# A change to a kernel

A Trainium2 kernel in raw Bass. Each change is traced through the code before it is run; then its result is given, and at the end why.

## The inputs

From the reference program:

~~~python
D_MODEL = 1024
BATCH = 1
SEQ = 512
DEPTH = 2
GRID_W = 64
CTX_LEN = 256
EPS = 1e-6
POOL_WINDOWS = (2, 4, 8, 16)
POOL_GROUPS = len(POOL_WINDOWS)
POOL_GROUP_DIM = D_MODEL // 8
POOL_WIDTH = POOL_GROUPS * POOL_GROUP_DIM
SGU_HEADS = 4
SGU_HEAD_DIM = D_MODEL // 8
SGU_WIDTH = SGU_HEADS * SGU_HEAD_DIM
CHUNK = 128
AB_IN = 2 * POOL_WIDTH + 3 * SGU_WIDTH
AB_MIX = POOL_WIDTH + SGU_WIDTH
FNET_HEADS = 4
FNET_HEAD_DIM = D_MODEL // 8
FNET_WIDTH = FNET_HEADS * FNET_HEAD_DIM
MLA_HEADS = 8
QK_NOPE = 64
QK_ROPE = 32
V_DIM = 64
Q_LORA = D_MODEL // 4
KV_LORA = D_MODEL // 8
MLA_WIDTH = MLA_HEADS * V_DIM
CD_IN = 2 * FNET_WIDTH + Q_LORA + KV_LORA + QK_ROPE + MLA_WIDTH
CD_MIX = FNET_WIDTH + MLA_WIDTH
ROPE_AXIS = QK_ROPE // 2
ROPE_BASE = 10000.0
Q_BLOCK = 128
ALPHA = (2 * DEPTH) ** 0.25
BETA = (8 * DEPTH) ** -0.25
N_EVEN = (DEPTH + 1) // 2
N_ODD = DEPTH // 2
CHUNK_2 = 64
HEAD_DIM = 64
N_HEADS_TOTAL = D_MODEL // HEAD_DIM
N_HEADS_B = N_HEADS_TOTAL // 4
def setup_inputs(seed=0):
    out = dict(first_inputs(seed))
    for name, value in second_inputs(seed + 1).items():
        if name != "x":
            out[name + "_2"] = value
    return out
def setup_inputs(seed=0):
    import zlib
    import numpy as np
    out = dict(_drawn_inputs(seed))
    spreads = {}
    factors = {'ctx': 8.0,
     'c_ctx': 5.279,
     'ab_b_mod': 8.0,
     'ab_pool_scale': 8.0,
     'ab_sgu_b': 8.0,
     'cd_b_mod': 8.0,
     'cd_q_norm': 8.0,
     'cd_kv_norm': 8.0,
     'cd_w_q_up': 6.632,
     'diff_lambda_k1_2': 8.0,
     'rel_bias_2': 2.681}
    for name, (base, spread) in spreads.items():
        noise = np.random.default_rng([zlib.crc32(name.encode()), seed]).standard_normal(out[name].shape)
        drawn = base * np.exp(spread * noise) if base else spread * noise
        out[name] = __import__('jax').numpy.asarray(drawn.astype(out[name].dtype))
    for name, factor in factors.items():
        out[name] = (out[name] * factor).astype(out[name].dtype)
    return out
~~~

## The kernel

This version passes the check below. Parts that the changes do not touch are left out, as marked.

~~~python
from contextlib import ExitStack
import math
import numpy as np
import concourse.bass as bass
from concourse import mybir
F32 = mybir.dt.float32
F32R = mybir.dt.float32r
ACT = mybir.ActivationFunctionType
ALU = mybir.AluOpType
AX = mybir.AxisListType
P = 128
D = 1024
KT = D // P
L = 512
LC = 256
LA = L + LC
NT = L // P
NC = LC // P
BANK = 512
# ... lines 20 to 23 left out
HALO = 8
# ... lines 25 to 30 left out
CW = 256
# ... lines 32 to 46 left out
CD_PIECES = {n: divmod(i, 4) for i, n in enumerate((4, 6, 7, 8, 10, 12, 14, 15, 21, 22, 23, 24, 26, 27, 28, 30))}
LATE_MOD = [("ab_w_mod", c0) for c0 in range(2 * D, 3 * D, CW)] + [("cd_w_mod", c0) for c0 in range(0, 3 * D, CW)]
# ... lines 49 to 51 left out
MOD_FIRST = (0, 4, 1, 5, 2, 6, 3, 7)
# ... lines 53 to 58 left out
for _i, _ch in enumerate((1, 2, 3, 4, 5, 8, 9)):
# ... lines 60 to 74 left out
    def mark(self, event):
        self.count += self.step
        self.values[event] = self.count
        return self.sem, self.step
# ... lines 79 to 87 left out
class Ring:
    def __init__(self, slots):
        self.slots, self.at = list(slots), 0
    def take(self):
        self.at += 1
        return self.slots[(self.at - 1) % len(self.slots)]
    def take_pair(self):
        if self.at % 2:
# ... lines 96 to 99 left out
def weight_plan():
# ... lines 101 to 104 left out
    for ch in (6, 0, 7, 1, 2, 3, 4, 5, 8, 9):
        add(("ab_in", ch), "ab_w_in", 0, "cols", ch * CW, CW, True)
    for c in range(4):
        add(("ab_out", c), "ab_w_out", 0, "rows", 256 * c, 2, True)
    for ch, (c0, n) in enumerate(CD_CHUNKS):
# ... lines 110 to 112 left out
    for c in range(4):
        add(("cd", c), "cd_w_out", 0, "rows", 256 * c, 2, True)
    for layer in range(DEPTH):
        for f in (1, 2):
            if f == 2:
                for c, (_, pieces) in enumerate(MIX_CHUNKS):
                    add(("mix_in", layer, c), "w_in_2", layer, "pieces", pieces, CW, True)
                for c in range(4):
                    add((("mix", layer), c), "w_out_2", layer, "rows", 256 * c, 2, True)
            for c in range(FF // CW):
                add(("gate", f, layer, c), f"ffn{f}_w_gate_2", layer, "cols", c * CW, CW, True)
                add(("up", f, layer, c), f"ffn{f}_w_up_2", layer, "cols", c * CW, CW, True)
            for c in (*range(FT // 2 - 3), FT // 2 - 2, FT // 2 - 1, FT // 2 - 3):
                add((("ffn", f, layer), c), f"ffn{f}_w_down_2", layer, "rows", 256 * c, 2, True)
    return plan, number
def mix_order():
# ... lines 129 to 131 left out
    def run(step, needs, *work):
        order.append(step)
        at = due(needs)
        for engine, us, event in work:
            free[engine] = at = max(free[engine], at) + us
            at += 0.15
            if event:
                made[event] = at
# ... lines 140 to 143 left out
    def step_of(stream):
# ... lines 145 to 163 left out
        if kind == "band_scores":
            return [("A", h // 2)] + [("at", i - 2)] * (i > 1), [("pe", 0.22 * n, None), ("dve", 2 * dve(n * P) + 0.1 * (n > 2), None),
                                                                ("act", act(n * P, 0.3), ("ae", i))]
        if kind == "band_turn":
            return [("ae", i)], [("pe", 0.112 * n, ("at", i)), ("act", act(n * P), ("ap", i))]
# ... lines 169 to 196 left out
    def dense():
        made[MIX_CHUNKS[0][0]], made[MIX_CHUNKS[1][0]], made["w", 2], made["w", 3] = -10.0, 2.0, 0.0, 4.0
        for c in range(2, len(MIX_CHUNKS)):
            name, j = MIX_CHUNKS[c][0]
            yield ("chunk", c), [], [("act", 1.95, None), ("dve", 2.35, ("w", c + 1))]
            if name == "V":
                for t in range(NT):
                    yield ("project_v", c, t), [("w", c)], [("pe", 2.9, None), ("act", act(CW), ("v", j, t))]
# ... lines 205 to 230 left out
    while product or any(heads) or any(streams):
        now = free["pe"]
        choices = [(due(h[1]), n, "source", n) for n, h in enumerate(heads) if h]
        choices += [(due(step_of(s)[0]), 10 + n, "stream", n) for n, s in enumerate(streams) if s]
# ... lines 235 to 251 left out
PLAN, CHUNK = weight_plan()
# ... lines 253 to 256 left out
def build(nc, A, out):
    ctx = ExitStack()
    names = [0]
    def sb(scope, name, shape, dt=F32):
        names[0] += 1
        return scope.enter_context(nc.sbuf_tensor(f"{name}_{names[0]}", shape, dt))
    with ctx:
        signals = []
        def signal(name, step=1):
            signals.append(Signal(ctx.enter_context(nc.semaphore(name)), step))
            return signals[-1]
        vecs_landed, ident_landed = signal("vectors_landed", 16), signal("ident_landed", 16)
        x_landed, ctx_landed = [signal(f"x_landed_{i}", 16) for i in range(NT)], signal("ctx_landed", 16)
        raw_landed = [signal(f"raw_landed_{i}", 16) for i in range(2)]
        mod_landed = [signal(f"mod_w_landed_{i}", 16) for i in range(8)]
        late_landed = [signal(f"late_mod_landed_{i}", 16) for i in range(3)]
        pool_w_landed, sgu_w_landed, sgu_b_landed = (signal(f"{n}_landed", 16) for n in ("pool_w", "sgu_w", "sgu_b"))
        pre_g_landed = signal("pre_g_landed", 16)
        count_landed, post_g_landed = signal("inv_count_landed", 16), signal("post_g_landed", 16)
        g_row_landed, b_row_landed = signal("g_row_landed", 16), signal("b_row_landed", 16)
        dft_d_landed, dft_l_landed, mla_landed = (signal(f"{n}_landed", 16) for n in ("dft_d", "dft_l", "mla"))
        band_landed, stick_landed = signal("band_bias_landed", 16), signal("stick_consts_landed", 16)
        lam_landed, dist_landed = signal("lambda_consts_landed", 16), signal("distances_landed", 16)
        stored = signal("stored", 16)
        psum_full = signal("psum_full")
        w_hi_made, silu_c_made, mod_row_made = signal("w_hi_made"), signal("silu_c_made"), signal("mod_row_made")
        scaled_act, h_hi_made, ab_kept = signal("scaled_by_act"), signal("h_hi_made"), signal("ab_kept")
        gb_silu, gate_row_made, normed = signal("gb_silu_made"), signal("gate_row_made"), signal("normed")
        cd_kept, squared, f_cs_made = signal("cd_kept"), signal("squared"), signal("f_cs_made")
        v_made, k_made, q_made, keys_shared = (signal(n) for n in ("v_made", "k_made", "q_made", "keys_shared"))
        exp_made, probs_turned = signal("exp_made"), signal("probs_turned_by_act")
        silu_made, ff_hi_made, mix_kept = signal("silu_made"), signal("ff_hi_made"), signal("mix_kept")
        lam_exp, stick_copied, stick_step = signal("lambda_exp_made"), signal("stick_copied"), signal("stick_step_act")
        attn_kept = signal("attention_kept_by_act")
        ln_put = signal("ln_put")
        swap_zeroed, slots_zeroed, q_turned = signal("rope_swap_zeroed"), signal("zero_rows_made"), signal("q_rope_put")
        mod_sum_made, silu_zeroed = signal("mod_sum_made"), signal("silu_zeroed")
        cols_made, mod_made, w_lo_made = signal("cols_made"), signal("mod_made"), signal("w_lo_made")
        scale_made, part_made, h_lo_made = signal("one_plus_scale_made"), signal("scaled_by_dve"), signal("h_lo_made")
        sgu_w_turned, diag_made, v_stats = signal("sgu_w_turned"), signal("gate_diag_made"), signal("v_stats_made")
        v_normed, u_gated_made, mixed = signal("v_normed"), signal("u_gated_made"), signal("mixed")
        biased, residual, kept_dve = signal("variance_biased"), signal("residual_step"), signal("latent_kept_by_dve")
        rope_step, maxed, turned_dve = signal("rope_step"), signal("row_max_made"), signal("probs_turned_by_dve")
        summed, gated, ff_lo_made = signal("reciprocal_made"), signal("up_gated"), signal("ff_lo_made")
        stick_dve = signal("stick_step_dve")
        attn_put, lam_made, weighed = signal("attention_put"), signal("lambda_made"), signal("maps_weighed")
        biased_in, ob_step = signal("scores_biased"), signal("subln_step")
        pool_biased = signal("mean_biased_by_pool")
        consts_set, zeroed, pooled = signal("consts_set"), signal("pool_in_zeroed"), signal("pooled")
        rsqrt_made, ln_made, masked, stick_cut = (signal(n) for n in ("rsqrt_made", "ln_made", "band_masked", "stick_masked"))
        bank_of, freed = {}, {}
        psum = ctx.enter_context(nc.psum_tensor("psum", [P, 8 * BANK], F32))
        def bank(b, n=BANK, off=0):
            return psum[:, b * BANK + off:b * BANK + off + n]
        def full(event, n=BANK, off=0):
            return bank(bank_of.get(event, 0), n, off)
        def rows(event, p0, p1, n=BANK, off=0):
            b = bank_of.get(event, 0)
            return psum[p0:p1, b * BANK + off:b * BANK + off + n]
        raw = [sb(ctx, "raw", [P, 2048]) for _ in range(2)]
# ... lines 317 to 328 left out
        work = [sb(ctx, "work", [P, BANK]) for _ in range(3)]
# ... lines 330 to 351 left out
        mod_row = [sb(first, "mod_row", [96, CW]) for _ in range(2)]
# ... lines 353 to 355 left out
        mod_w = [sb(mod_scope, "mod_w", [P, KT, CW]) for _ in range(8)]
# ... lines 357 to 360 left out
        late_sums = sb(sums_scope, "late_mod_w", [P, KT, CW])
# ... lines 362 to 366 left out
        v_norm = sb(ab, "v_norm", [P, 6, BANK])
# ... lines 368 to 370 left out
        late_w = [t[:, 0:3, :].rearrange("p a b -> p (a b)")[:, 0:KT * CW].rearrange("p (k n) -> p k n", n=CW) for t in (u_gated, silu_ga)]
# ... lines 372 to 455 left out
        def shape_of(c):
            _, _, kind, _, n, _ = PLAN[c]
            return (2, D) if kind == "rows" else (4 if kind == "fnet" else KT, n)
# ... lines 459 to 466 left out
        def weights(key):
            nk, n = shape_of(CHUNK[key])
            return [t[:, 0:nk * n].rearrange("p (k n) -> p k n", k=nk) for t in split_tiles(key)]
        def split_tiles(key):
            i = slot_of[key]
            if i < 2:
                return w_split[i]
            if key[0] == "ab_out":
                return ab_spare[i - 2]
            if key[0] == "cd":
                return cd_spare[i - 2]
            if key[0][0] == "mix":
                return mix_spare[i - 2]
            return [t[:, 4 * i - 8:4 * i - 4, :].rearrange("p k n -> p (k n)") for t in (ff_hi, ff_lo)]
# ... lines 481 to 487 left out
        def rows_of(hd):
            return slice(32 * ROPE_AT[hd % 4], 32 * ROPE_AT[hd % 4] + 32)
        def v_place(ch, t):
            return CW * (t % 2) if ch == 6 else 0
        def mod_turn_of(n):
            return MOD_FIRST.index(n) if n < 8 else n
# ... lines 494 to 504 left out
        work_number = {event: i for i, event in enumerate(work_order)}
# ... lines 506 to 526 left out
        def sync_program(sp):
            loaded = [0]
            def raws_to(end):
                while loaded[0] < min(end + 1, len(PLAN)):
                    c = loaded[0]
                    name, layer, kind, c0, n, _ = PLAN[c]
                    nk, width = shape_of(c)
                    if kind == "rows":
                        src = A[name][layer][c0:c0 + 2 * P, :]
                    elif kind == "pieces":
                        src = A[name][layer][:, c0[-1][0]:c0[-1][0] + c0[-1][1]]
                    else:
                        src = A[name][layer][:, c0:c0 + n]
                    dst = raw[c % 2][:, 0:nk * width].rearrange("p (k n) -> p k n", k=nk)
                    if c > 1:
                        before = key_of[c - 2]
                        if before[0] == "mod":
                            sp.wait_ge(*psum_full["modp", before[1]])
                        else:
                            sp.wait_ge(*w_lo_made[before])
                    if kind == "pieces" and len(c0) == 2:
                        first_piece = A[name][layer][:, c0[0][0]:c0[0][0] + P]
                        sp.dma_start(dst[:, :, 0:P], first_piece.rearrange("(k p) n -> p k n", p=P)).then_inc(*raw_landed[c % 2].mark(("first", c)))
                        dst = dst[:, :, P:CW]
                    sp.dma_start(dst, src.rearrange("(k p) n -> p k n", p=P)).then_inc(*raw_landed[c % 2].mark(c))
                    loaded[0] += 1
            def mod_chunk(w, c0):
                return A[w][0][:, c0:c0 + CW].rearrange("(k p) n -> p k n", p=P)
            for name, k in VECS:
                src = A[name]
                while len(src.shape) > 1:
                    src = src.rearrange("a b -> (a b)") if len(src.shape) == 2 else src.rearrange("a b c -> (a b c)")
                sp.dma_start(vec_rows[VOFF[name]:VOFF[name] + k, :], src.rearrange("(k p) -> k p", p=P)).then_inc(*vecs_landed.mark(name))
# ... lines 560 to 569 stand in the diff
                before = m - 1 if m > 12 else m - 3
                sp.wait_ge(*psum_full["modp", 8 + before if m > 2 else 7])
                w, c0 = LATE_MOD[m]
                sp.dma_start(late_w[s], mod_chunk(w, c0)).then_inc(*late_landed[s].mark(m))
            def inv_count(g):
                sp.wait_ge(*(pooled[g - 1] if g else psum_full["modp", 8 + 11]))
                sp.dma_start(inv_cnt[:, :], A["k_inv_count"][g].partition_broadcast(P)).then_inc(*count_landed.mark(g))
            raws_to(3)
            for m in range(3):
                late(m)
# ... lines 580 to 584 left out
            raws_to(4)
# ... lines 586 to 588 left out
            raws_to(5)
            for m in range(8, 12):
                late(m)
            raws_to(6)
            inv_count(0)
            late(12)
            raws_to(7)
# ... lines 596 to 598 left out
            raws_to(8)
# ... lines 600 to 602 left out
            raws_to(9)
            raws_to(CHUNK["ab_out", 0] + 2)
# ... lines 605 to 607 left out
            raws_to(CHUNK["cd_in", 0] + 5)
# ... lines 609 to 614 left out
            for i in range(4):
                if i == 2:
                    raws_to(CHUNK["cd_in", 0] + 6)
                at = rows_of(i)
                for k in range(2):
                    sp.dma_start(q_turn[:, k, :, ROPE_AT[i], :], q_heads[k][:, i::4, NOPE:QK]).then_inc(*mla_landed.mark("q_rope"))
                sp.dma_start(rope_c[at, :], A["k_rope_cos"][NOPE:QK, :]).then_inc(*mla_landed.mark("rope"))
                sp.dma_start(rope_s[at, :], A["k_rope_sin"][NOPE:QK, :]).then_inc(*mla_landed.mark("rope"))
                sp.dma_start(swap[at, at], A["k_rope_swap"][NOPE:QK, NOPE:QK]).then_inc(*mla_landed.mark("rope"))
            raws_to(CHUNK["cd_in", 0] + 6)
# ... lines 625 to 628 left out
            raws_to(CHUNK["cd", 0] + 5)
# ... lines 630 to 642 left out
            for layer in range(DEPTH):
                for s in (("ffn", 1, layer), ("mix", layer), ("ffn", 2, layer)):
                    begin = CHUNK["mix_in", layer, 0] if s[0] == "mix" else CHUNK["gate", s[1], layer, 0]
                    if s[0] == "ffn":
                        raws_to(begin + 4)
                        sp.wait_ge(*residual["scaled", before or "cd", NT - 1])
                        gains(s, layer)
                    if s[0] == "mix":
                        raws_to(begin + 3)
# ... lines 652 to 658 left out
                        raws_to(begin + 4)
                        sp.dma_start(sub_g[:, :], A["diff_subln_g_2"][layer].partition_broadcast(P)).then_inc(*lam_landed.mark(layer))
                        for i, name in enumerate(("q1", "k1", "q2", "k2")):
                            sp.dma_start(lam[:, i, :], A[f"diff_lambda_{name}_2"][layer].partition_broadcast(P)).then_inc(*lam_landed.mark(layer))
                        raws_to(CHUNK[s, 3])
# ... lines 664 to 666 left out
            raws_to(len(PLAN))
# ... lines 668 to 671 left out
        def tensor_program(pe):
# ... lines 673 to 688 left out
            def begin(key):
                pe.wait_ge(*w_lo_made[key])
                return weights(key)
            def end(key):
                psum_full.values["used", key] = psum_full.count
            def project(event, w, j, n, hi, lo, off, width, ring):
                b = claim(ring.take(), event)
                for k in range(KT):
                    m = mm3(psum[0:n, b * BANK:b * BANK + width], w[0][:, k, j:j + n], w[1][:, k, j:j + n],
                            tokens(hi, k, off, width), tokens(lo, k, off, width), k == 0, k == KT - 1)
                done(m, event)
            def project_tokens(event, w, n, hi, lo, t, ring):
                b = claim(ring.take(), event)
                for k in range(KT):
                    m = mm3(bank(b, n), tokens(hi, k, t * P, P), tokens(lo, k, t * P, P), w[0][:, k, :], w[1][:, k, :],
                            k == 0, k == KT - 1)
                done(m, event)
            def mod_product(n, w, b=None):
                event = ("modp", n)
                b = claim(rot.take() if b is None else b, event)
                for k in range(KT):
                    p0 = 32 * (k % 3)
                    m = mm(psum[p0:p0 + 32, b * BANK:b * BANK + CW], silu_c[:, k, :], w[:, k, :], k < 3, k > KT - 4)
# ... lines 712 to 721 left out
            def turn(kind, t, src, banks=None):
                for h in range(2):
                    b = claim(banks[h] if banks else rot.take(), (kind, t, h))
                    for k in range(4):
                        m = pe.transpose(bank(b, P, k * P), src[:, (4 * h + k) * P:(4 * h + k + 1) * P], ident[:, :])
# ... lines 727 to 740 left out
            def down_part(s, nk, hi, lo, c, i, off, ready, opens):
                w = weights((s, c))
                for h in range(2):
# ... lines 744 to 746 left out
                    for kk in range(2):
                        k = 2 * c + kk
                        ready(i, k, h)
                        m = mm3(bank(b), tokens(hi, k, off, P), tokens(lo, k, off, P), w[0][:, kk, h * BANK:(h + 1) * BANK],
                                w[1][:, kk, h * BANK:(h + 1) * BANK], opens and kk == 0, False)
                return m
            def down(s, nk, hi, lo, ready, follow):
                chunks = nk // 2
                last = [chunks - TAIL + c for c in range(TAIL)]
                for c in range(chunks - TAIL):
                    begin((s, c))
                    for i in range(NT):
                        m = down_part(s, nk, hi, lo, c, i, i * P, ready, c == 0)
                    done(m, ("chunk", s, c))
                    end((s, c))
                for i in range(NT):
                    order = last if i or chunks == TAIL else [last[0], last[2], last[3], last[1]]
                    for n, c in enumerate(order):
                        if i == 0:
                            pe.wait_ge(*w_lo_made[s, c])
                        m = down_part(s, nk, hi, lo, c, i, i * P, ready, chunks == TAIL and n == 0)
# ... lines 768 to 777 left out
                rot.at = 0
# ... lines 779 to 783 left out
                    b = claim(6 + j, ("xs", p, j))
                    for t in range(NT):
                        if p == 0:
                            pe.wait_ge(*x_landed[t]["all"])
                        m = pe.transpose(bank(b, P, t * P), X[:, t, (2 * p + j) * P:(2 * p + j + 1) * P], ident[:, :])
                    done(m, ("xs", p, j))
            def first_mods(p):
                for n in (p, p + 4):
                    pe.wait_ge(*mod_landed[n][n])
                    mod_product(n, mod_w[n], 4 + n // 4)
                for n in (p, p + 4):
# ... lines 795 to 801 stand in the diff
                        bank_of["v", 6, t] = t // 2
# ... lines 803 to 809 stand in the diff
                        claim(2 + j, event)
                    for k in (2 * p, 2 * p + 1):
                        m = mm3(full(event), w[0][:, k, j * P:(j + 1) * P], w[1][:, k, j * P:(j + 1) * P], main_hi[:, k, :], main_lo[:, k, :],
                                k == 0, k == KT - 1)
                    if p == 3:
                        done(m, event)
            pe.wait_ge(*silu_c_made["c_ctx"])
            features(0)
            first_mods(0)
            features(1)
# ... lines 820 to 830 left out
            rot.at = 0
# ... lines 832 to 841 left out
            for step in AB_STEPS:
# ... lines 843 to 846 left out
                elif kind == "v":
                    _, ch, t = step
                    w = begin(("ab_in", ch)) if t == 0 else weights(("ab_in", ch))
# ... lines 850 to 854 left out
                    for k in range(KT):
                        m = mm3(bank(b, CW, v_place(ch, t)), tokens(h_hi, k, t * P, P), tokens(h_lo, k, t * P, P), w[0][:, k, :], w[1][:, k, :],
# ... lines 857 to 869 left out
                elif kind == "group":
                    _, ch, j, r = step
                    w = begin(("ab_in", ch)) if j == r == 0 else weights(("ab_in", ch))
# ... lines 873 to 877 left out
                elif kind == "end":
                    end(("ab_in", step[1]))
# ... lines 880 to 894 left out
            def out_part(s, c, i, off):
                w = weights(("ab_out", c))
                for h in range(2):
# ... lines 898 to 900 left out
                    for kk in range(2):
# ... lines 902 to 904 left out
                        m = mm3(bank(b), tokens(h_hi, k, off, P), tokens(h_lo, k, off, P), w[0][:, kk, h * BANK:(h + 1) * BANK],
                                w[1][:, kk, h * BANK:(h + 1) * BANK], k == 0, k == KT - 1)
# ... lines 907 to 918 left out
            for c in range(2):
                begin(("ab_out", c))
# ... lines 921 to 931 left out
            for i in range(NT):
                for c in (2, 3):
                    if i == 0:
                        begin(("ab_out", c))
# ... lines 936 to 952 left out
            rot.at = 0
# ... lines 954 to 972 left out
            for ch in range(8):
                w = begin(("cd_in", ch))
# ... lines 975 to 991 left out
            def rope(event, src):
                b = claim(rot.take(), event)
                done(mm(bank(b), swap[:, :], src, True, True), event)
# ... lines 995 to 1024 left out
            def pair_keys(p):
                for r, (off, n) in enumerate(RANGES):
# ... lines 1027 to 1035 left out
            for c in range(2):
                w = begin(("fnet", c))
# ... lines 1038 to 1047 left out
            for n in range(len(seq) + 2):
                if n < len(seq):
# ... lines 1050 to 1060 left out
                    for r, (off, width) in enumerate(RANGES):
# ... lines 1062 to 1074 left out
                if 0 <= n - 2 < len(seq):
# ... lines 1076 to 1081 left out
                    for k in range(6):
                        for p0 in (0, 64):
                            m = mm(psum[p0:p0 + 64, b * BANK:b * BANK + 64], probsT[(n - 2) % 2][:, k * P + p0:k * P + p0 + 64],
# ... lines 1085 to 1104 left out
            def first_groups(s, groups, to):
                for half_ in range(2):
                    pe.wait_ge(*h_lo_made["rt", s, 2 * half_ + 1, 1])
                    for n, (event, key, j) in enumerate(groups):
                        w = begin(key) if half_ == 0 and j == 0 else weights(key)
# ... lines 1110 to 1115 left out
            def ffn(f, layer, before, more):
# ... lines 1117 to 1119 left out
                for c in range(1, FF // CW):
                    for kind in ("gate", "up"):
                        w = begin((kind, f, layer, c))
# ... lines 1123 to 1129 left out
            def mixing(layer, before):
                s = ("mix", layer)
                proj, soft, stick = Ring([0, 1]), Ring([2, 3, 4]), Ring([5, 6, 7])
                first_groups(before, [(("feature", s, piece[0]), ("mix_in", layer, c), j)
                                      for c in range(2) for j, piece in enumerate(MIX_CHUNKS[c][1])], s)
                chunk = [None]
                def attend(v, h, t, b, pt):
                    for k in range(t + 1):
                        for p0 in (0, 64):
                            m = mm(psum[p0:p0 + 64, b * BANK:b * BANK + 64], pt[:, k * P + p0:k * P + p0 + 64], v[:, k, h * 64:(h + 1) * 64],
                                   k == 0, k == t)
                    return m
                def turn_probs(event, src, t):
                    b = claim(soft.take(), event)
                    for k in range(t + 1):
                        m = pe.transpose(bank(b, P, k * P), src[:, k * P:(k + 1) * P], ident[:, :])
# ... lines 1146 to 1151 left out
                for step in MIX_ORDER:
                    kind = step[0]
                    if kind == "chunk":
# ... lines 1155 to 1157 left out
                        begin(chunk[0])
                    elif kind == "project":
                        _, c, j, half_ = step
                        event, w = ("feature", s, MIX_CHUNKS[c][1][j][0], 0), weights(chunk[0])
# ... lines 1162 to 1167 left out
                    elif kind == "project_v":
                        _, c, t = step
                        project_tokens(("value", s, c, t), weights(chunk[0]), CW, h_hi, h_lo, t, proj)
# ... lines 1171 to 1179 left out
                    elif kind == "band_turn":
                        _, i, h, t = step
                        pe.wait_ge(*exp_made["a", s, i])
                        turn_probs(("at", s, i), band_slot(i), t)
# ... lines 1184 to 1210 left out
                    elif kind == "stick_scores":
                        h = step[1]
                        p0 = 64 * (h % 2)
                        for part, (tiles, o) in enumerate((((0,), 0), ((1, 3), 512), ((2,), 1024))):
# ... lines 1215 to 1232 left out
                    elif kind == "stick_values":
# ... lines 1234 to 1237 left out
                        pe.wait_ge(*stick_step["weights", s, h])
                        for kt in range(NT):
                            m = mm(psum[p0:p0 + 64, b * BANK + kt * P:(b + 1) * BANK], v_c[:, kt, h * 64:(h + 1) * 64],
# ... lines 1241 to 1244 left out
                    elif kind == "assemble_turn":
                        t = step[1]
                        for part, (k0, k1) in enumerate(((0, 3), (3, 5))):
# ... lines 1248 to 1256 left out
                    elif kind == "out":
                        _, t, c = step
                        if c == 0:
                            soft.slots, soft.at = ([2, 3, 4, 5, 6, 7], [4, 5, 6, 7], [6, 7], [0, 1])[t], 0
                        if t == 0:
                            pe.wait_ge(*w_lo_made[s, c])
# ... lines 1263 to 1271 left out
                rot.at = 0
# ... lines 1273 to 1278 left out
        def scalar_program(act):
# ... lines 1280 to 1290 left out
            def split_hi(key):
                c = CHUNK[key]
                nk, n = shape_of(c)
                act.wait_ge(*raw_landed[c % 2][c])
# ... lines 1295 to 1298 left out
                act.activation(split_tiles(key)[0][:, 0:nk * n], raw[c % 2][:, 0:nk * n], ACT.Copy).then_inc(*w_hi_made.mark(key))
            def split_at(c):
                if c < len(PLAN) and PLAN[c][5]:
                    split_hi(key_of[c])
            def split_piece(c, i):
                key = ("cd", c)
                if i == 0:
                    act.wait_ge(*raw_landed[CHUNK[key] % 2][CHUNK[key]])
                    act.wait_ge(*psum_full["used", ("fnet", c)] if c < 2 else psum_full["queries", HEADS // 2 - 1])
                at = slice(i * BANK, (i + 1) * BANK)
                act.activation(split_tiles(key)[0][:, at], raw[CHUNK[key] % 2][:, at], ACT.Copy).then_inc(*w_hi_made.mark((key, i)))
            def copy(o, event, src, kept, name=None, func=ACT.Copy, **kw):
                act.wait_ge(*psum_full[event])
                act.activation(o, src, func, **kw).then_inc(*kept.mark(name or event))
# ... lines 1313 to 1318 left out
            def mod_copy(n):
                i = mod_turn_of(n)
                if i > 1:
                    act.wait_ge(*psum_full["modt", i - 2 if i > 9 else MOD_FIRST[i - 2]])
                event = ("modp", n)
                copy(mod_row[i % 2][:, :], event, rows(event, 0, 96, CW), mod_row_made, n)
            def turn(kind, t, hi, off, scale, shift):
# ... lines 1326 to 1335 left out
                act.activation(tokens(hi, slice(0, 4), off, P), wv, ACT.Copy).then_inc(*h_hi_made.mark(event))
# ... lines 1337 to 1339 left out
                act.activation(tokens(hi, slice(4, 8), off, P), wv, ACT.Copy).then_inc(*h_hi_made.mark(event))
            def split_hi_of(event, o, src, ready):
                act.wait_ge(*ready)
                act.activation(o, src, ACT.Copy).then_inc(*h_hi_made.mark(event))
            def gate_copy(event, s, h):
                copy(gate_rows[:, s, h * BANK:(h + 1) * BANK], event, full(event), gate_row_made)
# ... lines 1346 to 1355 left out
            def turn_hi(s, t):
                for h in range(2):
                    event = ("rt", s, t, h)
                    act.wait_ge(*psum_full[event])
                    act.activation(main_hi[:, 4 * h:4 * h + 4, t * P:(t + 1) * P], full(event).rearrange("p (k n) -> p k n", k=4),
                                   ACT.Copy).then_inc(*h_hi_made.mark(event))
            def residual_square(s, t):
# ... lines 1363 to 1366 left out
                act.activation(wide[0][:, :], psum[:, 2 * t * BANK:(2 * t + 2) * BANK], ACT.Square, scale=D ** -0.5,
# ... lines 1368 to 1388 left out
            def features(p):
                event, k = ("xs", p, 0), 2 * p
                w = work_tile(event)
                act.wait_ge(*work_free(event))
                act.wait_ge(*scale_made["ab", p])
                act.wait_ge(*psum_full[event])
                act.activation(w[:, :], full(event), ACT.Identity, scale=scale1[:, k, 0:1], bias=mod_ab[:, k, 0:1]).then_inc(*scaled_act.mark(event))
                freed[event] = scaled_act[event]
                act.wait_ge(*scaled_act[event])
                act.activation(main_hi[:, k, :], w[:, :], ACT.Copy).then_inc(*h_hi_made.mark(event))
                event = ("xs", p, 1)
# ... lines 1400 to 1412 stand in the diff
                if kind == "turn":
                    t = step[1]
                    turn("xt", t, h_hi, t * P, scale1[:, :, 1], mod_ab[:, 0:8, 1])
                elif kind == "split":
                    split_at(CHUNK["ab_in", step[1]])
                elif kind == "mod":
                    mod_copy(step[1])
                elif kind == "gate":
                    gate_copy(step, step[1], step[2])
                elif kind in ("group", "made"):
                    _, ch, j, r = step
# ... lines 1424 to 1494 left out
            for hd in range(4):
# ... lines 1496 to 1499 left out
                if hd == 1:
                    act.wait_ge(*rope_step["rope", "kr"])
                    for i in range(4):
                        at = rows_of(i)
                        act.activation(kT[i][at, :], krT[at, :], ACT.Copy).then_inc(*keys_shared.mark(i))
# ... lines 1505 to 1508 left out
            def pair_keys(p):
                if p > 1:
                    act.wait_ge(*psum_full["scores", 2 * p - 3, NT - 1, 0])
                for r, (off, n) in enumerate(RANGES):
                    event = ("keys", p, r)
                    for hd in (2 * p, 2 * p + 1):
                        p0 = 64 * (hd % 2)
                        copy(kT[hd % 4][p0:p0 + NOPE, off:off + n], event, rows(event, p0, p0 + NOPE, n), k_made, (hd, r))
                    freed[event] = k_made[hd, r]
            def pair_queries(p):
                event = ("queries", p)
                for hd in (2 * p, 2 * p + 1):
                    p0 = 64 * (hd % 2)
                    copy(qT[hd % 4][p0:p0 + NOPE, :], event, rows(event, p0, p0 + NOPE), q_made, ("head", hd))
# ... lines 1523 to 1533 left out
            for n in range(len(seq) + 2):
                if n < len(seq):
# ... lines 1536 to 1540 left out
                    act.activation(probs[n % 2][:, :], psum[:, b * BANK:b * BANK + LA], ACT.Exp, bias=stat("mla", n, 1, 2), scale=SC,
# ... lines 1542 to 1544 left out
                if 0 <= n - 1 < len(seq):
# ... lines 1546 to 1548 left out
                    copy(probsT[(n - 1) % 2][:, 0:BANK], event, full(event), probs_turned, ("mla", *seq[n - 1]))
# ... lines 1550 to 1561 left out
            def first_groups(before, sinks, split_after):
                for half_ in range(2):
                    for n, sink in enumerate(sinks):
# ... lines 1565 to 1571 left out
            def ffn(f, layer, before, more):
# ... lines 1573 to 1582 left out
                def up(k, half_, off, n):
                    event = ("up", s, k, half_)
                    act.wait_ge(*gated[event])
                    act.activation(ff_hi[:, k, off:off + n], work[used.index((k, half_)) % 3][:, 0:n], ACT.Copy).then_inc(*ff_hi_made.mark(event))
# ... lines 1587 to 1589 left out
                for c in range(1, FF // CW):
# ... lines 1591 to 1598 left out
            def mixing(layer, before):
# ... lines 1600 to 1606 left out
                for step in MIX_ORDER:
# ... lines 1608 to 1629 left out
                    elif kind == "band_turn":
                        _, i, h, t = step
                        event = ("at", s, i)
# ... lines 1633 to 1652 left out
                    elif kind == "stick_scores":
# ... lines 1654 to 1656 left out
                        for part, (o, n) in enumerate(((0, 512), (512, 512), (1024, 256))):
# ... lines 1658 to 1666 left out
                    elif kind == "stick_exp":
# ... lines 1668 to 1670 left out
                        act.activation(z[:, :], z[:, :], ACT.Exp).then_inc(*stick_step.mark(("weights", s, h)))
                    elif kind == "stick_values":
# ... lines 1673 to 1675 left out
                        copy(q_c[p0:p0 + 64, h // 2, :], event, rows(event, p0, p0 + 64), stick_step, ("values", s, h))
                    elif kind == "stick_split":
# ... lines 1678 to 1680 left out
                        for i in range(3):
                            act.activation(main_hi[:, 5 + i, :], q_c[:, i, :], ACT.Copy).then_inc(*h_hi_made.mark(("stick", s, i)))
                        split_at(CHUNK[s, 2])
                        split_at(CHUNK[s, 3])
                    elif kind == "assemble_turn":
                        t = step[1]
                        for part, (k0, k1) in enumerate(((0, 3), (3, 5))):
# ... lines 1688 to 1703 left out
        def vector_program(dve):
            def split_lo(key):
                c = CHUNK[key]
                nk, n = shape_of(c)
                hi, lo = split_tiles(key)
                dve.wait_ge(*w_hi_made[key])
                dve.tensor_tensor(lo[:, 0:nk * n], raw[c % 2][:, 0:nk * n], hi[:, 0:nk * n].bitcast(F32),
                                  ALU.subtract).then_inc(*w_lo_made.mark(key))
            def split_at(c):
                if c < len(PLAN) and PLAN[c][5]:
                    split_lo(key_of[c])
            def split_piece(c, i):
                key = ("cd", c)
                hi, lo = split_tiles(key)
                at = slice(i * BANK, (i + 1) * BANK)
                dve.wait_ge(*w_hi_made[key, i])
                dve.tensor_tensor(lo[:, at], raw[CHUNK[key] % 2][:, at], hi[:, at].bitcast(F32),
                                  ALU.subtract).then_inc(*w_lo_made.mark(key if i == 3 else (key, i)))
            def split_lo_of(event, o, src, hi):
                dve.wait_ge(*h_hi_made[event])
                dve.tensor_tensor(o, src, hi.bitcast(F32), ALU.subtract).then_inc(*h_lo_made.mark(event))
# ... lines 1725 to 1743 left out
            def turn(kind, t, hi, lo, off, scale, shift):
# ... lines 1745 to 1753 left out
                for h in range(2):
                    event = (kind, t, h)
                    ks = slice(4 * h, 4 * h + 4)
                    split_lo_of(event, tokens(lo, ks, off, P), work_tile(event)[:, :].rearrange("p (k n) -> p k n", k=4), tokens(hi, ks, off, P))
# ... lines 1758 to 1762 left out
            def layer_norm(s, t, tile, grow, g_row):
                event, y = ("y", s, t), psum[:, 2 * t * BANK:(2 * t + 2) * BANK]
# ... lines 1765 to 1772 left out
                for h in range(2):
                    w, sl = work_tile(("lnw", s, t, h)), slice(h * BANK, (h + 1) * BANK)
# ... lines 1775 to 1781 left out
                for h in range(2):
                    m = dve.bn_stats(stat("ln", i, 6 * h, 6 * h + 6), tile[:, h * BANK:(h + 1) * BANK])
# ... lines 1784 to 1788 left out
                if s == "cd":
# ... lines 1790 to 1792 left out
                    dve.scalar_tensor_tensor(out=tile, in0=tile, scalar=stat("ln", i, 12, 13), in1=g_row[:, :], op0=ALU.subtract,
# ... lines 1794 to 1808 left out
            def turn_lo(s, t):
                for h in range(2):
                    event = ("rt", s, t, h)
                    ks, at = slice(4 * h, 4 * h + 4), slice(t * P, (t + 1) * P)
                    split_lo_of(event, main_lo[:, ks, at], full(event).rearrange("p (k n) -> p k n", k=4), main_hi[:, ks, at])
                    freed[event] = h_lo_made[event]
            def residual_add(s, t):
                event, y, w = ("y", s, t), psum[:, 2 * t * BANK:(2 * t + 2) * BANK], wide[0]
# ... lines 1817 to 1841 left out
                        split_at(first_chunk + chunks + 1)
            def features(p):
                for n in (p, p + 4):
                    mod_turn(n)
                dve.wait_ge(*mod_made[p + 4])
                dve.tensor_scalar(scale1[:, 2 * p:2 * p + 2, :], mod_ab[:, 8 + 2 * p:10 + 2 * p, :], 1.0, None, ALU.add).then_inc(*scale_made.mark(("ab", p)))
                event, k = ("xs", p, 1), 2 * p + 1
                w = work_tile(event)
                dve.wait_ge(*work_free(event))
                dve.wait_ge(*psum_full[event])
# ... lines 1852 to 1865 stand in the diff
                heads = [4 * t + hd for hd in range(4)]
                places = [full(("v", 6 + hd // 2, t), P, hd % 2 * P + v_place(6 + hd // 2, t)) for hd in range(4)]
                dve.wait_ge(*psum_full["v", 7, t])
                for i, ps in zip(heads, places):
                    m = dve.bn_stats(stat("v", i, 0, 6), ps)
                m.then_inc(*v_stats.mark((t, 0)))
                dve.wait_ge(*v_stats[t, 0])
                for i in heads:
                    m = dve.bn_aggr(stat("v", i, 6, 8), stat("v", i, 0, 6))
                m.then_inc(*v_stats.mark((t, 1)))
# ... lines 1876 to 1878 left out
                for hd, i, ps in zip(range(4), heads, places):
                    m = dve.tensor_scalar(v_norm[:, t, hd * P:(hd + 1) * P], ps, stat("v", i, 6, 7), stat("v", i, 8, 9), ALU.subtract, ALU.mult)
# ... lines 1881 to 1883 left out
            for step in AB_STEPS:
# ... lines 1885 to 1890 left out
                elif kind == "split":
                    split_at(CHUNK["ab_in", step[1]])
# ... lines 1893 to 1937 left out
            for n, event in enumerate(AB_MID):
# ... lines 1939 to 2047 left out
            def pair_ropes(p):
                if p > 1:
                    dve.wait_ge(*psum_full["scores", 2 * p - 3, NT - 1, 0])
                for hd in (2 * p, 2 * p + 1):
                    at = rows_of(hd)
                    dve.tensor_copy(qT[hd % 4][at, :], q_rope[at, hd // 4, :]).then_inc(*q_turned.mark(hd))
# ... lines 2054 to 2067 left out
            for n in range(len(seq) + 2):
                if n < len(seq):
# ... lines 2070 to 2072 left out
                    dve.tensor_reduce(stat("mla", n, 0, 1), psum[:, b * BANK:b * BANK + LA], AX.X, ALU.max).then_inc(*maxed.mark(("raw", event)))
                    dve.wait_ge(*maxed["raw", event])
# ... lines 2075 to 2079 left out
                if 0 <= n - 1 < len(seq):
# ... lines 2081 to 2085 left out
                    dve.tensor_copy(probsT[(n - 1) % 2][:, BANK:LA], full(event, LA - BANK)).then_inc(*turned_dve.mark(("mla", hd, t)))
# ... lines 2087 to 2110 left out
            def first_groups(before, sinks, split_after):
                for half_ in range(2):
                    for n, sink in enumerate(sinks):
# ... lines 2114 to 2119 left out
            def ffn(f, layer, before, more):
                s = ("ffn", f, layer)
                used = []
                def up(k, half_, off, n):
# ... lines 2124 to 2130 left out
                    dve.tensor_tensor(ff_lo[:, k, off:off + n], w, ff_hi[:, k, off:off + n].bitcast(F32), ALU.subtract).then_inc(*ff_lo_made.mark(event))
                sinks = [lambda half_: None] * 2 + [lambda half_, j=j: up(j, half_, *HALVES[half_]) for j in range(2)]
                first_groups(before, sinks, CHUNK["gate", f, layer, 1])
                for c in range(1, FF // CW):
# ... lines 2135 to 2140 left out
            def mixing(layer, before):
# ... lines 2142 to 2150 left out
                def minus_lambda():
                    dve.wait_ge(*lam_exp[s])
                    dve.tensor_tensor(lam_s[:, 4:5], lam_s[:, 2:3], lam_s[:, 3:4], ALU.subtract).then_inc(*lam_made.mark(("difference", s)))
# ... lines 2154 to 2156 left out
                for step in MIX_ORDER:
# ... lines 2158 to 2166 left out
                    elif kind == "band_scores":
# ... lines 2168 to 2173 left out
                        if i > 1:
                            dve.wait_ge(*psum_full["at", s, i - 2])
# ... lines 2176 to 2242 left out
                    elif kind == "stick_sums":
# ... lines 2244 to 2249 left out
                        dve.tensor_tensor(z[:, o:o + width], z[:, o:o + width], full(event, width), ALU.subtract).then_inc(*stick_dve.mark(("sums", s, h, kt)))
# ... lines 2251 to 2266 left out
                    elif kind == "assemble_turn":
# ... lines 2268 to 2273 left out
                        for part, (k0, k1) in enumerate(((0, 3), (3, 5))):
                            event, n, at = ("ot", s, t, part), k1 - k0, slice(t * P, (t + 1) * P)
                            split_lo_of(event, main_lo[:, k0:k1, at], full(event, n * P).rearrange("p (k n) -> p k n", k=n), main_hi[:, k0:k1, at])
# ... lines 2277 to 2295 left out
        def gpsimd_program(pool):
# ... lines 2297 to 2306 left out
            for g, window in enumerate(POOL_WINDOWS):
# ... lines 2308 to 2311 left out
                src, width, span, side = pooled_in[:, g, :], LA + 3 * HALO, 1, 0
                while span < window:
                    width -= span
                    dst = sums[:, side, :]
                    pool.tensor_tensor(dst[:, 0:width], src[:, 0:width], src[:, span:span + width], ALU.add).then_inc(*pooled.mark(("sum", g, span)))
                    pool.wait_ge(*pooled["sum", g, span])
                    src, side, span = dst, 1 - side, 2 * span
                for r, (off, n) in enumerate(RANGES):
                    o, a = PAD_OFF[r] - window // 2, pooled_in[:, g, PAD_OFF[r]:PAD_OFF[r] + n]
                    pool.tensor_tensor(src[:, o:o + n], src[:, o:o + n], inv_cnt[:, off:off + n], ALU.mult).then_inc(*pooled.mark(("mean", g, r)))
                    pool.wait_ge(*pooled["mean", g, r])
                    pool.tensor_tensor(a, src[:, o:o + n], a, ALU.subtract).then_inc(*pooled.mark(g))
# ... lines 2324 to 2399 left out
def shape_constants():
# ... lines 2401 to 2418 left out
    rows = []
    for w in POOL_WINDOWS:
# ... lines 2421 to 2424 left out
        rows.append(np.concatenate(row))
# ... lines 2426 to 2434 left out
def kernel(**inputs):
# ... lines 2436 to 2445 left out
    A = {n: nc.dram_tensor(f"in_{n}", a.shape, mybir.dt.from_np(a.dtype), kind="ExternalInput").ap()
# ... lines 2447 to 2451 left out
~~~

## The check

Each version is built for the chip and then run in the instruction-level simulator with its race detector on. The run must end, and the outputs must be finite and agree with the reference within bounds. A version can fail by a data race, a semaphore race, a deadlock, NaN or inf, wrong values, a read of memory that it has not written, or a refusal by the build. The simulator fills memory that was never written with NaN and refuses most reads of bytes that still belong to an earlier tile.

## Change 1, to the kernel above

~~~diff
--- before.py
+++ after.py
@@ -560,10 +560,14 @@
             sp.dma_start(ident[:, :], A["k_ident"]).then_inc(*ident_landed.mark("all"))
             for t in range(NT):
                 sp.dma_start(X[:, t, :], A["x"][0, t * P:(t + 1) * P, :]).then_inc(*x_landed[t].mark("all"))
-            for n in MOD_FIRST:
-                sp.dma_start(mod_w[n][:, :, :], mod_chunk("ab_w_mod", n * CW)).then_inc(*mod_landed[n].mark(n))
-                if n == 4:
-                    raws_to(1)
+            for p in range(4):
+                for c, ch in enumerate((6, 0)):
+                    src = A["ab_w_in"][0][2 * p * P:2 * (p + 1) * P, ch * CW:(ch + 1) * CW]
+                    sp.dma_start(raw[c][:, p * BANK:(p + 1) * BANK].rearrange("p (k n) -> p k n", k=2),
+                                 src.rearrange("(k p) n -> p k n", p=P)).then_inc(*raw_landed[c].mark(("rows", p)))
+                for n in (p, p + 4):
+                    sp.dma_start(mod_w[n][:, :, :], mod_chunk("ab_w_mod", n * CW)).then_inc(*mod_landed[n].mark(n))
+            loaded[0] = 2
             sp.dma_start(CTX[:, :, :], A["ctx"][0].rearrange("(t p) d -> p t d", p=P)).then_inc(*ctx_landed.mark("all"))
             def late(m):
                 s = m % 3 if m < 12 else 0
@@ -795,7 +799,8 @@
                     mod_turn(n, 4 + n // 4)
             def parts_of(p):
                 pe.wait_ge(*h_lo_made["xs", p, 1])
-                w = begin(("ab_in", 6)) if p == 0 else weights(("ab_in", 6))
+                pe.wait_ge(*w_lo_made[("ab_in", 0) if p == 3 else ("rows", 0, p)])
+                w = weights(("ab_in", 6))
                 for t in range(NT):
                     if p == 0 and t % 2 == 0:
                         claim(t // 2, ("v", 6, t + 1))
@@ -803,7 +808,7 @@
                     for k in (2 * p, 2 * p + 1):
                         mm3(full(("v", 6, t), CW, v_place(6, t)), tokens(h_hi, k, t * P, P), tokens(h_lo, k, t * P, P), w[0][:, k, :],
                             w[1][:, k, :], k == t % 2 == 0, k == KT - 1)
-                w = begin(("ab_in", 0)) if p == 0 else weights(("ab_in", 0))
+                w = weights(("ab_in", 0))
                 for j in range(2):
                     event = ("ab", 0, j, 0)
                     if p == 0:
@@ -1400,13 +1405,13 @@
                 act.wait_ge(*part_made["sum", event])
                 act.activation(main_hi[:, k + 1, :], work_tile(event)[:, :], ACT.Copy).then_inc(*h_hi_made.mark(event))
             for p in range(4):
+                for ch in (6, 0):
+                    c, at = CHUNK["ab_in", ch], slice(p * BANK, (p + 1) * BANK)
+                    act.wait_ge(*raw_landed[c]["rows", p])
+                    act.activation(split_tiles(("ab_in", ch))[0][:, at], raw[c][:, at], ACT.Copy).then_inc(*w_hi_made.mark(("rows", ch, p)))
                 mod_copy(p)
                 mod_copy(p + 4)
-                if p == 0:
-                    split_at(CHUNK["ab_in", 6])
                 features(p)
-                if p == 0:
-                    split_at(CHUNK["ab_in", 0])
             turn("xt", 4, h_hi, L, scale1[:, :, 1], mod_ab[:, 0:8, 1])
             for step in AB_STEPS:
                 kind = step[0]
@@ -1852,14 +1857,16 @@
                 dve.wait_ge(*scale_made["ab", p])
                 dve.tensor_scalar(w[:, :], full(event), scale1[:, k, 0:1], mod_ab[:, k, 0:1], ALU.mult, ALU.add).then_inc(*part_made.mark(("sum", event)))
                 freed[event] = part_made["sum", event]
-                if p == 0:
-                    split_at(CHUNK["ab_in", 6])
                 dve.wait_ge(*part_made["sum", event])
                 for j in range(2):
                     split_lo_of(("xs", p, j), main_lo[:, 2 * p + j, :], work_tile(("xs", p, j))[:, :], main_hi[:, 2 * p + j, :])
-                if p == 0:
-                    split_at(CHUNK["ab_in", 0])
             for p in range(4):
+                for ch in (6, 0):
+                    c, at = CHUNK["ab_in", ch], slice(p * BANK, (p + 1) * BANK)
+                    hi, lo = split_tiles(("ab_in", ch))
+                    dve.wait_ge(*w_hi_made["rows", ch, p])
+                    dve.tensor_tensor(lo[:, at], raw[c][:, at], hi[:, at].bitcast(F32),
+                                      ALU.subtract).then_inc(*w_lo_made.mark(("ab_in", ch) if p == 3 else ("rows", ch, p)))
                 features(p)
             turn("xt", 4, h_hi, h_lo, L, scale1[:, :, 1], mod_ab[:, 0:8, 1])
             def v_norms(t):
~~~

### Trace

1. The diff, hunk by hunk.
 - sync_program: the loop over `MOD_FIRST` is replaced by four passes p. Each pass sends two quarter loads (chunks 6 and 0) into `raw[0]` and `raw[1]`, marked `("rows", p)` on `raw_landed[0]` and `raw_landed[1]`, then loads `mod_w[p]` and `mod_w[p+4]`. After the loop comes `loaded[0] = 2`.
 - tensor_program, `parts_of`: a wait on `w_lo_made[("rows", 0, p)]`, or on `("ab_in", 0)` at p = 3, replaces the two `begin` calls made at p = 0.
 - scalar_program: each p splits a 512-column quarter of both chunks, waiting on `raw_landed[c]["rows", p]` and marking `w_hi_made`; the two full `split_at` calls go.
 - vector_program: each p subtracts the matching quarter, waiting on `w_hi_made` and marking `w_lo_made`; the two full `split_at` calls go.

2. Shapes and places. The plan adds chunk 6 first and chunk 0 second, so c = 0 and 1, matching `enumerate((6, 0))`. Each of these two "cols" chunks is 8 × 256 = 2048 columns, the width of `raw`. Pass p takes weight rows 256p to 256p+255, which as `"(k p) n -> p k n"` are k-tiles 2p and 2p+1. The destination is columns 512p to 512p+511, viewed as k = 2 by 256. The old full load put k-tile k at columns 256k, so p = 0 gives 0–511, p = 2 gives 1024–1535, p = 3 gives 1536–2047. The bytes land where `weights(("ab_in", 6))` looks for them.

3. Do the tensor reads stay behind the splits? `parts_of(p)` uses `for k in (2 * p, 2 * p + 1)`, exactly quarter p. The Vector loop runs ch 6 before ch 0, so `w_lo_made` counts rows(6,0), rows(0,0), rows(6,1), and so on, with `("ab_in", 6)` seventh and `("ab_in", 0)` eighth. Waiting on the ch 0 mark of pass p therefore covers ch 6 as well: counts 2, 4, 6, 8. Each subtract waits on `w_hi_made["rows", ch, p]`, so the high half is also finished. The wait dropped by removing `begin` is replaced by a wait in every pass.

4. Can the raw slots be overwritten too early? `raws_to(3)` now starts with c = 2, whose predecessor is `("ab_in", 6)`. It waits on `w_lo_made` under that name, still marked, at p = 3. `raw[0]` is then read out by both engines: the Vector subtract is last, and it waited for the Scalar copy. For c = 3 the same holds with `("ab_in", 0)`. That reuse is ordered.

5. Is there a cycle? The sync loop contains no wait in its four passes, so every load issues. At p = 0 Scalar waits only for quarter loads, then does `mod_copy(0)`. Vector waits for Scalar, then reaches `features(0)`. Tensor needs `mod_landed[0]` and `mod_landed[4]` for its first products, neither depending on the splits. Its transposes of the modulation rows need Scalar's copies, which come after quarter loads that need nothing else. `parts_of(0)` then needs the Vector results. No loop appears in the printed lines.

6. Are the operands legal? The copies and subtracts use the same SBUF tiles and dtypes as the full-size split, sliced at 512-column offsets, with no new memory and no PSUM operand. The `.bitcast(F32)` on the high half is kept. Nothing here looks refused.

7. Now the counts on `raw_landed[0]`. It has step 16, so `mark(("rows", p))` gives 16, 32, 48 and 64. All four increments come from separate `sp.dma_start` calls. Between the rows-0 and rows-1 loads of one slot the queue holds only the other slot's quarter and two `mod_w` loads. Sync executes no `wait_ge` among them, so all four quarter loads of a slot can be in flight together.

8. What does Scalar's wait prove? At p = 0 it runs `act.wait_ge(*raw_landed[c]["rows", p])`, meaning value ≥ 16, then reads `raw[0][:, 0:512]`. Is a value of 16 tied to the rows-0 load? The Trainium skill's DMA page says that a DMA is spread over up to 16 engines which finish independently, and that completion is not FIFO per issuing engine. It names this case: with two DMAs in flight on one semaphore, the wait for the first can pass on early increments of the second. Each quarter load spans 128 partitions, so k = 16 engines post a +1 each. Ten from rows 0 and six from rows 1 already make 16, while partitions served by the other six engines are still stale.

9. Does another line order them? A load that waited on consumption of the previous quarter would. `raws_to` does that with `sp.wait_ge(*w_lo_made[before])`, but the new loop has nothing like it. Scalar's pass p does not wait on `mod_landed`. The intermediate `mod_w` loads separate issue times, not completion. The thresholds 32 and 48 at p = 1 and 2 have the same fault; only 64 at p = 3, the total of all four, is sound. `raw_landed[1]` repeats it with chunk 0.

10. How did the old lines stand? Chunks 0 and 1 each had one load on their own semaphore. The printed two-part "pieces" load marks `("first", c)` and then c, and `split_hi` waits on c, the total. `mod_landed` has eight signals, one per load. The new partial waits are therefore a new pattern. Whether left-out lines wait midway on `vecs_landed` or `mla_landed` is not visible, and the verdict does not rest on them.

11. Weighing. Layout, reuse, weight counts and progress close. The unclosed place is the partial waits on `raw_landed[0]` and `raw_landed[1]`: 16, 32 and 48 can be met by increments of different, unordered DMAs. The read of `raw` before its quarter has landed is a data race as a consequence, but the ambiguous wait comes first, at Scalar's first `("rows", 0)` wait. The forecast is a semaphore race reported by the detector.

Verdict before the run: it fails with a semaphore race (chance of passing: 7 in 100).

### Result

The version failed with a semaphore race.

~~~text
SemaphoreRace: Activation (I-15855) waits for semaphore $107 raw_landed_0 >= 16, which can be met by SP (I-66) (incremented it to 16) and also by SP (I-78) (incremented it to 64): on hardware the wait may pass after either.
~~~

## Trying a fix

Steps 7 to 9 found this: `$107 raw_landed_0 >= 16` is Scalar's first `("rows", 0)` wait. SP I-66 and I-78, which took the count to 16 and 64, are unordered quarter loads. `raw_landed[1]` has the same fault, so each of the eight loads needs its own semaphore.

~~~diff
--- before.py
+++ after.py
@@ -269,4 +269,5 @@
         x_landed, ctx_landed = [signal(f"x_landed_{i}", 16) for i in range(NT)], signal("ctx_landed", 16)
         raw_landed = [signal(f"raw_landed_{i}", 16) for i in range(2)]
+        rows_landed = [[signal(f"rows_landed_{i}_{p}", 16) for p in range(4)] for i in range(2)]
         mod_landed = [signal(f"mod_w_landed_{i}", 16) for i in range(8)]
         late_landed = [signal(f"late_mod_landed_{i}", 16) for i in range(3)]
@@ -565,5 +566,5 @@
                     src = A["ab_w_in"][0][2 * p * P:2 * (p + 1) * P, ch * CW:(ch + 1) * CW]
                     sp.dma_start(raw[c][:, p * BANK:(p + 1) * BANK].rearrange("p (k n) -> p k n", k=2),
-                                 src.rearrange("(k p) n -> p k n", p=P)).then_inc(*raw_landed[c].mark(("rows", p)))
+                                 src.rearrange("(k p) n -> p k n", p=P)).then_inc(*rows_landed[c][p].mark(("rows", p)))
                 for n in (p, p + 4):
                     sp.dma_start(mod_w[n][:, :, :], mod_chunk("ab_w_mod", n * CW)).then_inc(*mod_landed[n].mark(n))
@@ -1408,5 +1409,5 @@
                 for ch in (6, 0):
                     c, at = CHUNK["ab_in", ch], slice(p * BANK, (p + 1) * BANK)
-                    act.wait_ge(*raw_landed[c]["rows", p])
+                    act.wait_ge(*rows_landed[c][p]["rows", p])
                     act.activation(split_tiles(("ab_in", ch))[0][:, at], raw[c][:, at], ACT.Copy).then_inc(*w_hi_made.mark(("rows", ch, p)))
                 mod_copy(p)
~~~

Each quarter's 16 can come only from its own load. `raw_landed` then starts with c = 2 and c = 3, issued after the last quarter subtracts. The printed signals number 103, so eight more make 111, below 256 unless reserved ones bind. The sync loop still has no wait, so no cycle appears. The main risk is a fault in left-out lines that the first race hid. Chance of passing: 90 in 100.

The patched version passed the check.

The run confirms that with eight semaphores no race, wrong value or blocked wait remains; the patched version was not run on a chip. The patch cures the fault: each quarter wait is now for the whole count of one load. It adds no wait and takes eight more semaphores. The try says that each of the eight loads needs its own semaphore, which is stricter than the rule: the two quarters of one pass could share one if both reads came after a wait for 32, the total of the two loads. The printed lines show no other place to mend. No run tested the `raw_landed[1]` part alone.

## Why change 1 failed

A wait below the total of the DMAs in flight on one semaphore does not identify any one of them; the message and the skill's DMA page both say so. Before the change, chunks 0 and 1 were one load each, and `raws_to` held the next load into a slot until the subtract had read the last one.

A chip could read stale data too: that page reports stale reads on trn2 in one test program where two DMAs in flight shared a semaphore.

The trace in hindsight. The forecast was right. Steps 7 to 9 decided it.

Step 2 takes c = 0 and 1 from the plan order although part of `weight_plan` is left out. Step 5 assumes how the modulation rows are transposed, in lines left out. The patched version keeps the layout, the Tensor waits and the slot reuse of steps 2 to 6 unchanged, so the simulator found no fault in them.

The waits at 32 and 48 and those on `raw_landed[1]`, in step 9, were not run to a message of their own. The patched version has none of these partial waits.

To carry over. When several DMAs increment one semaphore, check every wait that counts only some of them. It is safe if each increment that it does not count is ordered after the wait, or after the increments that it counts; the order of issue alone gives neither. Otherwise wait for the total, or give the DMAs that are waited for apart their own semaphores.
